# A change to a kernel

A Trainium2 kernel in raw Bass. Each change is traced through the code before it is run; then its result is given, and at the end why.

## The inputs

From the reference program:

~~~python
D_MODEL = 1024
BATCH = 1
SEQ = 256
DEPTH = 1
GRID_W = 64
CTX_LEN = 256
D_MIX = D_MODEL
GLA_WIDTH = D_MIX // 2
GLA_HEADS = 4
GLA_DV = GLA_WIDTH // GLA_HEADS
GLA_DK = GLA_DV // 2
GLA_QK = GLA_HEADS * GLA_DK
GATE_RANK = 16
GATE_NORMALIZER = 16.0
CHUNK = 64
CONV_WIDTH = D_MIX - GLA_WIDTH
CONV_K = 3
N_EXPERTS = 32
TOP_K = 4
D_FF = D_MODEL
SWIGLU_LIMIT = 7.0
SWIGLU_ALPHA = 1.702
MOE_BLOCK = 256
EPS = 1e-6
Q_END = GLA_QK
K_END = Q_END + GLA_QK
V_END = K_END + GLA_WIDTH
R_END = V_END + GLA_WIDTH
AF_END = R_END + GATE_RANK
AB_END = AF_END + GATE_RANK
B_END = AB_END + CONV_WIDTH
C_END = B_END + CONV_WIDTH
PROJ_WIDTH = C_END + CONV_WIDTH
PROJ_SPLITS = (Q_END, K_END, V_END, R_END, AF_END, AB_END, B_END, C_END)
kernel_name = 'hybrid_gla_shortconv_moe_dit'
_drawn_inputs = setup_inputs
def setup_inputs(seed: int = 0) -> dict:
    key = jax.random.key(seed)
    ks = jax.random.split(key, 23)
    def nrm(k, shape, scale):
        return jax.random.normal(k, shape, jnp.float32) * scale
    return {
        'x': nrm(ks[0], (BATCH, SEQ, D_MODEL), 1.0),
        'c': nrm(ks[1], (BATCH, D_MODEL), 1.0),
        'ctx': nrm(ks[2], (BATCH, CTX_LEN, D_MODEL), 1.0),
        'c_ctx': nrm(ks[3], (D_MODEL,), 1.0),
        'w_ada': nrm(ks[4], (DEPTH, D_MODEL, 6 * D_MODEL), D_MODEL ** -0.5),
        'b_ada': nrm(ks[5], (DEPTH, 6 * D_MODEL), 0.01),
        'norm1_w': 1.0 + nrm(ks[6], (DEPTH, D_MODEL), 0.02),
        'w_in': nrm(ks[7], (DEPTH, D_MODEL, PROJ_WIDTH), D_MODEL ** -0.5),
        'a_up_f': nrm(ks[8], (DEPTH, GATE_RANK, GLA_QK), GATE_RANK ** -0.5),
        'a_bias_f': nrm(ks[9], (DEPTH, GLA_QK), 0.5),
        'a_up_b': nrm(ks[10], (DEPTH, GATE_RANK, GLA_QK), GATE_RANK ** -0.5),
        'a_bias_b': nrm(ks[11], (DEPTH, GLA_QK), 0.5),
        'gla_norm_w': 1.0 + nrm(ks[12], (DEPTH, GLA_DV), 0.02),
        'conv_w': nrm(ks[13], (DEPTH, CONV_K, CONV_WIDTH), CONV_K ** -0.5),
        'w_out': nrm(ks[14], (DEPTH, D_MIX, D_MODEL), D_MIX ** -0.5),
        'norm2_w': 1.0 + nrm(ks[15], (DEPTH, D_MODEL), 0.02),
        'router_w': nrm(ks[16], (DEPTH, D_MODEL, N_EXPERTS), D_MODEL ** -0.5),
        'router_b': nrm(ks[17], (DEPTH, N_EXPERTS), 0.01),
        'w_gu': nrm(ks[18], (DEPTH, N_EXPERTS, D_MODEL, 2 * D_FF), D_MODEL ** -0.5),
        'b_gu': nrm(ks[19], (DEPTH, N_EXPERTS, 2 * D_FF), 0.01),
        'w_dn': nrm(ks[20], (DEPTH, N_EXPERTS, D_FF, D_MODEL), D_FF ** -0.5),
        'b_dn': nrm(ks[21], (DEPTH, N_EXPERTS, D_MODEL), 0.01),
        'final_norm_w': 1.0 + nrm(ks[22], (D_MODEL,), 0.02),
    }
def setup_inputs(seed=0):
    import zlib
    import numpy as np
    out = dict(_drawn_inputs(seed))
    spreads = {}
    factors = {'gla_norm_w': 10.329,
     'router_b': 11.22,
     'b_gu': 8.0,
     'b_dn': 29.017,
     'final_norm_w': 24.199,
     'norm2_w': 2.675}
    for name, (base, spread) in spreads.items():
        noise = np.random.default_rng([zlib.crc32(name.encode()), seed]).standard_normal(out[name].shape)
        drawn = base * np.exp(spread * noise) if base else spread * noise
        out[name] = jnp.asarray(drawn.astype(out[name].dtype))
    for name, factor in factors.items():
        out[name] = (out[name] * factor).astype(out[name].dtype)
    return out
~~~

## The kernel

This version passes the check below. Parts that the changes do not touch are left out, as marked.

~~~python
from contextlib import ExitStack
import concourse.bass as bass
from concourse import mybir
F32 = mybir.dt.float32
F32R = mybir.dt.float32r
BF16 = mybir.dt.bfloat16
I32 = mybir.dt.int32
U32 = mybir.dt.uint32
ALU = mybir.AluOpType
ACT = mybir.ActivationFunctionType
AX = mybir.AxisListType
P = 128
D = 1024
KC = D // P
NT = 512
SEQ = 256
GRID_W = 64
HEADS, DK, DV = 4, 64, 128
QK = HEADS * DK
GLA_W = HEADS * DV
CONV_W = D - GLA_W
RANK = 16
CH = 64
NCH = SEQ // CH
E = 32
TOPK = 4
FF = D
LIMIT, ALPHA, EPS = 7.0, 1.702, 1e-6
GATE_NORM = 16.0
# ... lines 30 to 33 left out
TOK = 64
ITEMS = E + (SEQ * TOPK - E) // TOK
GROUP = 4
GROUPS = -(-ITEMS // GROUP)
ICOLS = GROUPS * GROUP + 1
SLOTS = 6
GU, DN = 4, 2
SPLIT = 6
PIECE = SPLIT // 2
HI_BUFS = 3
WHOLE = KC - SPLIT
HEAD_TILES = ([("ada", NT * n) for n in range(5)]
# ... lines 46 to 49 left out
NHEAD = len(HEAD_TILES)
FIRST_SLOT = (-NHEAD) % SLOTS
def head_slot(t):
    return (t + FIRST_SLOT) % SLOTS
def head_nth(t):
    return sum(head_slot(u) == head_slot(t) for u in range(t))
LAST_JOB = ([f"ada{a}" for a in range(5)] + ["qk3", "v3", "r1", "c1", "x1", "b1"]
            + [f"ada{a}" for a in range(5, 10)] + ["wo01", "wo11", "ada10", "ada11"])
HEAD_USES = [sum(head_slot(t) == j for t in range(NHEAD)) for j in range(SLOTS)]
JOBS = {}
BANK_USES = [0] * 8
def add_job(name, bank):
    JOBS[name] = (bank, BANK_USES[bank])
    BANK_USES[bank] += 1
def plan_jobs():
# ... lines 65 to 67 left out
    def job(name, banks):
        n = turn.get(banks, 0)
        turn[banks] = n + 1
        add_job(name, banks[n % len(banks)])
# ... lines 72 to 75 left out
        for half in range(2):
# ... lines 77 to 94 left out
        for half in range(2):
# ... lines 96 to 110 left out
    job("ada9", (1, 0))
    for half in range(2):
        for t in range(2):
            job(f"wo{half}{t}", (4, 5, 6))
    for t in range(10, 12):
        job(f"ada{t}", (1, 0))
    for t in range(2):
        for half in range(2):
            job(f"h2T{t}{half}", (2, 3))
    job("logits", (7,))
    job("rank", (0,))
    job("turn", (1,))
    job("start", (7,))
    job("items", (2,))
    job("bias0", (3,))
    job("bias1", (4,))
def hybrid_layer(nc, x, c, ctx_tok, c_ctx, w_ada, b_ada, norm1_w, w_in, a_up_f, a_bias_f, a_up_b, a_bias_b,
                 gla_norm_w, conv_w, w_out, norm2_w, router_w, router_b, w_gu, b_gu, w_dn, b_dn,
                 final_norm_w, out):
    plan_jobs()
    with ExitStack() as stack:
        base = (nc.sbuf_base + 63) // 64 * 64
        cursor = [base]
        def at(name, shape, dt=F32, offset=None):
            n = 4
            for s in shape[1:]:
                n *= s
            if dt == BF16:
                n //= 2
            n = (n + 31) // 32 * 32
            o = cursor[0] if offset is None else offset
            if offset is None:
                cursor[0] += n
            return nc.alloc_sbuf_tensor_at(name, shape, dt, offset=o)
        ring = at("ring", [P, SLOTS, KC, NT])
        ring_lo = [at(f"ring_lo{j}", [P, KC, NT], F32R, offset=base + 4 * KC * NT * j) for j in range(SLOTS)]
        hn2_at = cursor[0]
# ... lines 148 to 152 left out
        bias_items = at("bias_items", [P, 16, ICOLS])
        item_pos = at("item_pos", [P, 2, ICOLS])
        item_w = at("item_w", [P, 2, ICOLS])
        ident = at("ident", [P, P])
        slot_no = at("slot_no", [P, 2, TOK])
        ones = at("ones", [P, P])
        fold = at("fold", [P, TOK])
        table = at("table", [1, ICOLS + 1], I32)
        eps_col = at("eps_col", [P, 1])
        one_col = at("one_col", [P, 1])
        loop_at = cursor[0]
        xs = at("xs", [P, KC, 2 * TOK], F32R)
        gu_rows = at("gu_rows", [P, GU * NT])
        act_st = at("act_st", [P, KC, 2 * TOK], F32R)
        parts_at = cursor[0]
        hn2_parts = at("hn2_parts", [P, 2, 3, D], BF16)
        w_hi = at("w_hi", [P, HI_BUFS, 2, PIECE, NT], F32R)
        ident_bf = at("ident_bf", [P, P], BF16)
        y_hi = at("y_hi", [P, D], F32R)
        y_lo = at("y_lo", [P, D], F32R)
        pick = at("pick", [P, 2, 2 * TOK], BF16)
        pick_w = at("pick_w", [P, 2, 2 * TOK])
        put = at("put", [P, SEQ], F32R)
        slot_w = at("slot_w", [P, 1])
        gu_b = at("gu_b", [P, 2, 4, TOK])
        gu_c = at("gu_c", [P, 2, 4, TOK])
        sig = at("sig", [P, 2, 2, TOK])
        gated = at("gated", [P, 2, 2, TOK])
        act_full = at("act_full", [P, 2, 2, TOK])
        assert cursor[0] <= nc.sbuf_usable_end, (cursor[0], nc.sbuf_usable_end)
        cursor[0] = loop_at
        hnT_at = cursor[0]
        hnT = at("hnT", [P, 2, KC, SEQ])
        st_at = cursor[0]
        assert parts_at == st_at
        states = at("states", [P, 4, NCH, DV])
        mod = at("mod", [P, 2, D])
        resid = at("resid", [P, 2, D], offset=cursor[0])
        g1_bc = at("g1_bc", [P, D])
        norm_bc = at("norm_bc", [P, D])
        bias_at = cursor[0]
        ada_bias = at("ada_bias", [P, 2, NT])
        v_at = cursor[0]
        v_rows = at("v_rows", [P, 4, GLA_W])
        k_ctx = at("k_ctx", [P, 2, QK])
        yT = at("yT", [P, KC, SEQ])
        gate_at = cursor[0]
        aT = at("aT", [2 * RANK, 2 * SEQ])
        up_blk = at("up_blk", [2 * RANK, 2 * QK])
        a_bias = at("a_bias", [P, 2 * QK])
        la_at = cursor[0]
        la = at("la", [P, 4, 2 * QK])
        cmix_at = cursor[0]
        c_mix = at("c_mix", [P, KC, 2, 64])
        call_at = cursor[0]
# ... lines 208 to 217 left out
        sums = at("sums", [P, 16])
        rstd = at("rstd", [P, 16])
        decay = at("decay", [P, 4, 2 * NCH])
        assert cursor[0] <= nc.sbuf_usable_end, (cursor[0], nc.sbuf_usable_end)
        x_mix = at("x_mix", [P, 4, D], offset=hn2_at)
        k_end = at("k_end", [P, 4, 2, QK], offset=hn2_at)
        ada_bias4 = at("ada_bias4", [P, 4, NT], offset=v_at)
        r_rows = at("r_rows", [P, 2, GLA_W], offset=h1_at)
        qk_rows = at("qk_rows", [P, 2, 2 * QK], offset=h1_at + 4096)
        q_dec = at("q_dec", [P, 4, SEQ], offset=la_at)
        k_inv = at("k_inv", [P, 4, SEQ], offset=la_at + 4096)
        scores = at("scores", [P, 2, HEADS, 2, CH], offset=cmix_at)
        conv_u = at("conv_u", [P, 4, SEQ], offset=hnT_at + 8192)
        conv_y = at("conv_y", [P, 4, SEQ], offset=hnT_at + 12288)
        o_rows = at("o_rows", [P, 2, GLA_W], offset=hnT_at + 8192)
        o_sq = at("o_sq", [P, 2, GLA_W], offset=hnT_at + 12288)
        keep = at("keep", [P, HEADS, 2, CH], offset=gate_at)
        scaled = at("scaled", [P, GLA_W], offset=gate_at + 2048)
        h2T = at("h2T", [P, KC, SEQ], offset=hnT_at)
        bgu_rows = at("bgu_rows", [E, 2 * FF], offset=hnT_at + 8192)
        bdn_rows = at("bdn_rows", [E, D], offset=hnT_at + 4096)
        r_w = at("r_w", [P, KC, E], offset=cmix_at)
        rt_at = cmix_at + 1024
        r_b = at("r_b", [P, E], offset=rt_at)
        logit = at("logit", [P, 2, E], offset=rt_at + 128)
        top = at("top", [P, 2, 8], offset=rt_at + 384)
        top_i = at("top_i", [P, 2, 8], U32, offset=rt_at + 448)
        top_f = at("top_f", [P, 2, TOPK], offset=rt_at + 512)
        soft = at("soft", [P, 2, TOPK], offset=rt_at + 544)
        soft_s = at("soft_s", [P, 2], offset=rt_at + 576)
        soft_r = at("soft_r", [P, 2], offset=rt_at + 608)
        w_top = at("w_top", [P, 2, TOPK], offset=rt_at + 640)
        sel = at("sel", [P, 2, E], offset=rt_at + 672)
        w_full = at("w_full", [P, 2, E], offset=rt_at + 928)
        pos = at("pos", [P, 2, E], offset=rt_at + 1184)
        e_no = at("e_no", [P, E], offset=rt_at + 1440)
        i_no = at("i_no", [P, ICOLS], offset=rt_at + 1568)
        i_no64 = at("i_no64", [P, ICOLS], offset=rt_at + 1792)
        limits = at("limits", [E, 3], offset=rt_at + 2016)
        more = at("more", [E, 3], offset=rt_at + 2048)
# ... lines 258 to 264 left out
        routeT = at("routeT", [E, 2, SEQ], offset=call_at + 2048)
# ... lines 266 to 270 left out
        bank = [stack.enter_context(nc.psum_tensor(f"bank{b}", [P, NT], F32)) for b in range(8)]
        acc = bank[0:4]
# ... lines 273 to 275 left out
        def sem(name):
            return stack.enter_context(nc.semaphore(name))
        def sems(name, n):
            return [sem(f"{name}{i}") for i in range(n)]
# ... lines 280 to 282 left out
        read = sems("bank_read", 8)
# ... lines 284 to 286 left out
        l_xres, l_norm2, l_router, l_bgu, l_bdn, l_fin, stored = (
            sem(n) for n in ("load_xres", "load_norm2", "load_router", "load_bgu", "load_bdn", "load_fin", "stored"))
        pool_step = sem("pool_step")
        step, at_step = [0], {}
        c_sigd, c_silud, c_ready = sem("c_sigmoid"), sem("c_silu"), sem("c_cols")
        ada_used = sem("ada_bias_used")
        mod_ready = sem("mod_ready")
        sq_done, rs_sqrt, rs_done, hn_step, hn_ready = (
            sem(n) for n in ("squares", "roots", "rstd_ready", "hn_scaled", "hn_ready"))
        z_step, e_step, ln_step, la_ready = (sem(n) for n in ("z_step", "exp_step", "ln_step", "la_ready"))
        k_ready, bx, qd_ready = sem("k_end_ready"), sem("b_exp"), sem("qk_decayed")
        conv_step, yconv, st_step, sc_zero = (
            sem(n) for n in ("conv_step", "y_conv", "state_step", "scores_zeroed"))
        o_step, o_sum, o_root, r_sig, r_silu, y_ready = (
            sem(n) for n in ("o_step", "o_sum", "o_root", "r_sigmoid", "r_silu", "y_rows"))
        h1_ready, h_sq, h_root, h_step, hn2_ready = (
            sem(n) for n in ("h1_ready", "h_sq", "h_root", "h_step", "hn2_ready"))
        rt, rt_exp, rt_sel, rt_pos, rt_own, rt_T, tab_ready, it_ready = (
            sem(n) for n in ("route_step", "route_exp", "selected", "positions", "owners", "routeT_ready",
                             "table_ready", "items_ready"))
        part_a, part_r, part_b, part_c = sem("part_0"), sem("part_0_rest"), sem("part_1"), sem("part_2")
        acc_open = sem("acc_open")
        hi_done, lo_done = sem("w_hi_done"), sem("w_lo_done")
        rows_out, folded = sem("gu_rows_out"), sem("folded")
        biased, gate_c, up_c, sig_done, gated_s, actf, acth, act_ready = (
            sem(n) for n in ("gu_biased", "gate_clamped", "up_clamped", "sigmoid", "gated", "act_full",
                                  "act_hi", "act_ready"))
        scattered, turned, put_ready, slot_w_ready = (
            sem(n) for n in ("scattered", "pick_turned", "put_ready", "slot_w_ready"))
        pick_ready, pickw_ready = sem("pick_ready"), sem("pick_w_ready")
        gathered, xs_hi_s, xs_ready = sem("gathered"), sem("xs_hi_ready"), sem("xs_ready")
        yhi_s, ylo_s = sems("y_hi_ready", 2), sems("y_lo_ready", 2)
        f_step, f_sq, f_root = sem("final_step"), sem("final_sq"), sem("final_root")
        def await_bank(eng, name):
            b, n = JOBS[name]
            if n:
                eng.wait_ge(read[b], n)
            return bank[b]
        def await_job(eng, name):
            b, n = JOBS[name]
            eng.wait_ge(full[b], n + 1)
            return bank[b]
        def after_job(eng, name):
            b, n = JOBS[name]
            eng.wait_ge(full[b], n + 1)
        def filled(ins, name):
            ins.then_inc(full[JOBS[name][0]], 1)
        def was_read(ins, name):
            ins.then_inc(read[JOBS[name][0]], 1)
        def after_read(eng, name):
            b, n = JOBS[name]
            eng.wait_ge(read[b], n + 1)
        def tok(g):
            return lambda k: hnT[:, g // 2, k, (g % 2) * P:(g % 2 + 1) * P]
        block = stack.enter_context(nc.Block())
        @block.sync
        def _(sp):
            source = {"ada": w_ada[0], "in": w_in[0], "out": w_out[0]}
            sp.dma_start(c_rows[0:KC, :], c[0].rearrange("(k p) -> k p", p=P)).then_inc(l_c, 16)
            sp.dma_start(c_rows[KC:2 * KC, :], c_ctx.rearrange("(k p) -> k p", p=P)).then_inc(l_c, 16)
            for t, (what, col) in enumerate(HEAD_TILES):
                j, n = head_slot(t), head_nth(t)
                if n:
                    after_job(sp, LAST_JOB[t - SLOTS])
                sp.dma_start(ring[:, j], source[what].rearrange("(k p) n -> p k n", p=P)[:, :, col:col + NT])\
                    .then_inc(landed[j], 16)
                if t in (1, 2):
                    half, src = t - 1, (x, ctx_tok)[t - 1]
                    sp.dma_start(x_mix[half * 64:half * 64 + 64], src[0].rearrange("(m p) n -> p m n", p=64))\
                        .then_inc(l_x, 16)
            for j in range(SLOTS):
                after_job(sp, LAST_JOB[NHEAD - SLOTS + j])
                w, col = (w_gu, NT * j) if j < GU else (w_dn, NT * (j - GU))
                sp.dma_start(ring[:, j], w[0, 0].rearrange("(k p) n -> p k n", p=P)[:, :, col:col + NT])\
                    .then_inc(landed[j], 16)
            sp.wait_ge(tab_ready, 1)
            n_items = sp.value_load(table[0:1, ICOLS:ICOLS + 1], min_val=1, max_val=ITEMS)
            with sp.Fori(0, GROUPS) as g:
                with sp.If(g * GROUP + 1 < n_items):
                    with sp.Fori(0, GROUP) as r:
                        i = sp.snap(g * GROUP + r + 1)
                        with sp.If(i < n_items):
                            e = sp.value_load(table[0:1, bass.ds(i, 1)], min_val=0, max_val=E - 1)
                            for j in range(SLOTS):
                                w = w_gu if j < GU else w_dn
                                col = NT * (j if j < GU else j - GU)
                                sp.wait_ge(used[j], i + 1)
                                sp.dma_start(ring[:, j], w[0][bass.ds(e, 1)].rearrange("e (k p) n -> p (e k) n", p=P)
                                             [:, :, col:col + NT]).then_inc(landed[j], 16)
            for j in range(SLOTS):
                sp.wait_ge(used[j], n_items + 1)
            sp.dma_start(fin_n[:, :], final_norm_w.partition_broadcast(P)).then_inc(l_fin, 16)
            for t in range(2):
                sp.wait_ge(f_step, 10 + 2 * t)
                sp.dma_start(out[0, t * P:(t + 1) * P, :], fin_y[:, t, :]).then_inc(stored, 16)
            sp.wait_ge(stored, 32)
        @block.gpsimd
        def _(pool):
            def made(ins, name=None):
                step[0] += 1
                ins.then_inc(pool_step, 1)
                pool.wait_ge(pool_step, step[0])
                if name:
                    at_step[name] = step[0]
            def select(view, op, base_, pattern, mult, fill):
                return pool.affine_select(out=view, in_=view, compare_op=op, fill=fill, base=base_,
                                          pattern=pattern, channel_multiplier=mult)
# ... lines 394 to 442 left out
            for t in range(6, 12):
# ... lines 444 to 446 left out
                if t == 8:
                    pool.wait_ge(y_ready, 2)
                    pool.dma_start(h1[:, :, :], x[0].rearrange("(t p) n -> p t n", p=P)).then_inc(l_xres, 16)
                    after_job(pool, "yT1")
                    pool.dma_start(bgu_rows[:, :], b_gu[0]).then_inc(l_bgu, 16)
            pool.wait_ge(ada_used, 10)
            pool.dma_start(r_w[:, :, :], router_w[0].rearrange("(k p) e -> p k e", p=P)).then_inc(l_router, 16)
            pool.dma_start(r_b[:, :], router_b[0].partition_broadcast(P)).then_inc(l_router, 16)
            exact = dict(allow_small_or_imprecise_dtypes=True)
            made(pool.iota(e_no[:, :], pattern=[[1, E]], base=0, channel_multiplier=0, **exact))
            made(pool.iota(i_no[:, :], pattern=[[1, ICOLS]], base=0, channel_multiplier=0, **exact))
            made(pool.iota(i_no64[:, :], pattern=[[TOK, ICOLS]], base=0, channel_multiplier=0, **exact))
            made(pool.iota(limits[:, :], pattern=[[TOK, 3]], base=TOK, channel_multiplier=0, **exact))
            made(pool.iota(e_col[:, :], pattern=[[0, 1]], base=0, channel_multiplier=1, **exact))
            made(pool.memset(below[:, :], 1.0))
            made(pool.memset(tri[:, :], 1.0))
            made(select(below[:, :], ALU.is_gt, 0, [[1, E]], -1, 0.0))
            made(select(tri[:, :], ALU.is_ge, 0, [[1, P]], -1, 0.0), "tables")
            after_job(pool, "logits")
            pool.dma_start(bdn_rows[:, :], b_dn[0]).then_inc(l_bdn, 16)
        @block.scalar
        def _(act):
            def copy(o, i):
                return act.activation(o, i, ACT.Copy)
            act.wait_ge(l_c, 32)
            act.activation(c_sig[:, :], c_rows[:, :], ACT.Sigmoid).then_inc(c_sigd, 1)
            act.wait_ge(l_x, 32)
            for m in range(4):
                act.activation(hnT[:, 0, 4 * (m % 2):4 * (m % 2) + 4, :], x_mix[:, m, :].rearrange("p (a b) -> p a b", a=4),
                               ACT.Square, accum_out=sums[:, m:m + 1]).then_inc(sq_done, 1)
                act.wait_ge(sq_done, m + 1)
            act.wait_ge(pool_step, at_step["ident"])
            act.activation(rstd[:, 0:4], sums[:, 0:4], ACT.Sqrt, bias=eps_col[:, 0:1], scale=1.0 / D)\
                .then_inc(rs_sqrt, 1)
            for m in range(4):
                for half in range(2):
                    ps = await_job(act, f"hnT{m}{half}")
                    src = ps[:, :].rearrange("p (k s t) -> p s k t", k=4, s=2)
                    for s in range(2):
                        ins = copy(hnT[:, s, 4 * half:4 * half + 4, m * 64:(m + 1) * 64], src[:, s])
                        if s:
                            was_read(ins, f"hnT{m}{half}")
            ps = await_job(act, "aa")
            was_read(copy(aT[:, :], ps[0:2 * RANK, :]), "aa")
            for g in range(4):
                ps = await_job(act, f"qk{g}")
                if g < 2:
                    was_read(copy(qk_rows[:, g, :], ps[:, :]), f"qk{g}")
# ... lines 495 to 499 left out
            for g in range(4):
                act.wait_ge(e_step, g + 1)
                act.activation(la[:, g, :], la[:, g, :], ACT.Ln, bias=one_col[:, 0:1]).then_inc(ln_step, 1)
            for g in range(4):
                ps = await_job(act, f"v{g}")
                was_read(copy(v_rows[:, g, :], ps[:, :]), f"v{g}")
            for g in range(4):
                ps = await_job(act, f"kp{g}")
                was_read(act.activation(k_end[:, g], ps[:, :].rearrange("p (d n) -> p d n", d=2), ACT.Exp), f"kp{g}")
            ps = await_job(act, "dec")
            was_read(act.activation(decay[:, :, :].rearrange("p d (g h) -> p d g h", g=4), ps[:, 0:32].rearrange("p (g dp h) -> p dp g h", g=4, dp=4),
                                    ACT.Exp), "dec")
            for t in range(2):
                ps = await_job(act, f"bT{t}")
                src = ps[:, :].rearrange("p (d t) -> p d t", d=4)
                if t == 0:
# ... lines 516 to 518 left out
            for t in range(2):
                ps = await_job(act, f"r{t}")
                was_read(copy(r_rows[:, t, :], ps[:, :]), f"r{t}")
            for half in range(2):
                ps = await_job(act, f"c{half}")
                was_read(copy(conv_u[:, 2 * half:2 * half + 2, :], ps[:, :].rearrange("p (f t) -> p f t", f=2)),
                         f"c{half}")
            for t in range(2):
                ps = await_job(act, f"oi{t}")
                if t == 0:
                    act.wait_ge(yconv, 2)
# ... lines 530 to 533 left out
            for t in range(2):
                act.activation(o_sq[:, t, :], r_rows[:, t, :], ACT.Sigmoid).then_inc(r_sig, 1)
            for t in range(2):
                ps = await_job(act, f"yT{t}")
                was_read(copy(yT[:, 0:4, t * P:(t + 1) * P], ps[:, :].rearrange("p (f t) -> p f t", f=4)), f"yT{t}")
            for t in range(2):
                act.wait_ge(h1_ready, 4)
                act.activation(hn2[:, t, :], h1[:, t, :], ACT.Square, accum_out=sums[:, 12 + t:13 + t])\
                    .then_inc(h_sq, 1)
            act.wait_ge(h_sq, 2)
            act.activation(rstd[:, 12:14], sums[:, 12:14], ACT.Sqrt, bias=eps_col[:, 0:1], scale=1.0 / D)\
                .then_inc(h_root, 1)
            for t in range(2):
                act.wait_ge(hn2_ready, t + 1)
                copy(hn2_parts[:, t, 0, :], hn2[:, t, :]).then_inc(part_a, 1)
                for half in range(2):
                    ps = await_job(act, f"h2T{t}{half}")
                    was_read(copy(h2T[:, 4 * half:4 * half + 4, t * P:(t + 1) * P],
                                  ps[:, :].rearrange("p (k t) -> p k t", k=4)), f"h2T{t}{half}")
            act.wait_ge(rt, 3)
            act.activation(soft[:, :, :], soft[:, :, :], ACT.Exp).then_inc(rt_exp, 1)
            for t in range(2):
                act.wait_ge(part_r, t + 1)
                copy(hn2_parts[:, t, 1, :], resid[:, t, :]).then_inc(part_b, 1)
            def biases_out(half):
                ps = await_job(act, f"bias{half}")
                was_read(copy(bias_items[:, 8 * half:8 * half + 8, :],
                              ps[:, 0:8 * ICOLS].rearrange("p (f i) -> p f i", f=8)), f"bias{half}")
            def xs_first():
                copy(xs[:, :, 0:TOK], gather_ps[:, :].rearrange("p (k m) -> p k m", k=KC)).then_inc(xs_hi_s, 1)
            def y_first(h):
                act.activation(y_hi[:, h * NT:(h + 1) * NT], mm[h][:, :], ACT.Copy, scale=slot_w[:, 0:1])\
                    .then_inc(yhi_s[h], 1)
            biases_out(0)
            act.wait_ge(gathered, 1)
            xs_first()
            biases_out(1)
            act.activation(sig[:, 0], gu_c[:, 0, 0:2, :], ACT.Sigmoid, scale=ALPHA)
            act.wait_ge(tab_ready, 1)
            n_items = act.value_load(table[0:1, ICOLS:ICOLS + 1], min_val=1, max_val=ITEMS)
            with act.Fori(0, GROUPS) as g:
                with act.If(g * GROUP < n_items):
                    with act.Fori(0, GROUP) as r:
                        i = act.snap(g * GROUP + r)
                        with act.If(i < n_items):
                            i4 = act.snap(i * GU)
                            def halve(j):
                                act.wait_ge(landed[j], 16 * (i + HEAD_USES[j] + 1))
                                b = (j - HI_BUFS) % SLOTS
                                act.wait_ge(used[b], i + (2 if j >= HI_BUFS else 1))
                                for p in range(2):
                                    k = WHOLE + p * PIECE
                                    copy(w_hi[:, j % HI_BUFS, p], ring[:, j, k:k + PIECE, :]).then_inc(hi_done, 1)
                            def rows(j):
                                act.wait_ge(used[j], i + 2)
                                copy(gu_rows[:, j * NT:(j + 1) * NT], mm[j % 2][:, :]).then_inc(rows_out, 1)
                            def sigmoid(j):
                                act.wait_ge(gate_c, i4 + j + 1)
                                act.activation(sig[:, j % 2], gu_c[:, j % 2, 0:2, :], ACT.Sigmoid, scale=ALPHA)\
                                    .then_inc(sig_done, 1)
# ... lines 594 to 608 left out
                            act.wait_ge(turned, i + 1)
                            copy(put[:, :], gather_ps[:, 0:SEQ]).then_inc(put_ready, 1)
                            copy(slot_w[:, :], gather_ps[:, SEQ:SEQ + 1]).then_inc(slot_w_ready, 1)
                            sigmoid(2)
                            halve(5)
# ... lines 614 to 621 left out
            y_first(1)
            act.activation(rstd_f[:, 0:2], eps_col[:, 0:1].broadcast_to([P, 2]), ACT.Sqrt).then_inc(f_sq, 1)
            act.wait_ge(f_sq, 1)
            for t in range(2):
# ... lines 626 to 632 left out
        def _(dve):
            dve.wait_ge(c_sigd, 1)
            dve.tensor_tensor(c_rows[:, :], c_rows[:, :], c_sig[:, :], ALU.mult).then_inc(c_silud, 1)
            ps = await_job(dve, "cT")
            dve.tensor_copy(c_mix[:, :, :, :], ps[:, 0:2 * KC].rearrange("p (s k) -> p k s", s=2)
                            .unsqueeze(3).broadcast_to([P, KC, 2, 64])).then_inc(c_ready, 1)
            was_read(dve.tensor_copy(c_all[:, :, :], ps[:, 0:KC].unsqueeze(2).broadcast_to([P, KC, P])), "cT")
            def landed_bias(t):
                if t < 4:
                    dve.wait_ge(l_bias4, 16)
                    return ada_bias4[:, t, :]
                dve.wait_ge(l_bias[t % 2], 16 * (t // 2 - 1))
                return ada_bias[:, t % 2, :]
            def ada_add(t, dst):
                ps = await_job(dve, f"ada{t}")
                was_read(dve.tensor_tensor(dst, ps[:, :], landed_bias(t), ALU.add), f"ada{t}")
                after_read(dve, f"ada{t}")
                dve.engine_nop().then_inc(ada_used, 1)
            def ada_scale(t, dst, cols):
                ps = await_job(dve, f"ada{t}")
                was_read(dve.scalar_tensor_tensor(out=dst, in0=ps[:, :], scalar=1.0, in1=landed_bias(t),
                                                  op0=ALU.add, op1=ALU.add), f"ada{t}")
                after_read(dve, f"ada{t}")
                ins = dve.tensor_tensor(dst, dst, norm_bc[:, cols], ALU.mult)
                ins.then_inc(ada_used, 1)
# ... lines 658 to 673 left out
            def zrow(g):
                return k_end[:, g].rearrange("p d n -> p (d n)")
            dve.wait_ge(l_abias, 32)
            for g in range(4):
                ps = await_job(dve, f"z{g}")
                was_read(dve.tensor_tensor(zrow(g), ps[:, :], a_bias[:, :], ALU.add), f"z{g}")
                after_read(dve, f"z{g}")
# ... lines 681 to 694 left out
            for t in range(2):
                ps = await_job(dve, f"qkT{t}")
                after_read(dve, f"bT{t}")
                dve.wait_ge(bx, t + 1)
# ... lines 699 to 710 left out
            for half in range(2):
                ps = await_job(dve, f"x{half}")
                after_read(dve, f"c{half}")
                u = conv_u[:, 2 * half:2 * half + 2, :]
# ... lines 715 to 730 left out
            for half in range(2):
                ps = await_job(dve, f"b{half}")
                was_read(dve.tensor_tensor(yT[:, 4 + 2 * half:6 + 2 * half, :],
                                           ps[:, :].rearrange("p (f t) -> p f t", f=2),
# ... lines 735 to 738 left out
            for s in range(7):
                for dp in range(4):
                    fwd = dp < 2
                    name = f"kvf{s}" if fwd else f"kvb{s}"
                    ps = await_job(dve, name)
                    kv = ps[:, dp % 2 * DV:(dp % 2 + 1) * DV]
                    if s < 4:
# ... lines 746 to 769 left out
            for t in range(2):
                for odd, name in enumerate((f"sce{t}", f"sco{t}")):
                    ps = await_job(dve, name)
                    was_read(dve.copy_predicated(
                        scores[:, t, odd:HEADS:2].rearrange("p h d t -> p h (d t)"),
# ... lines 775 to 777 left out
            for t in range(2):
                after_read(dve, f"oi{t}")
                for odd, name in enumerate((f"oe{t}", f"oo{t}")):
                    ps = await_job(dve, name)
                    dst = o_rows[:, t, :].rearrange("p (h v) -> p h v", h=HEADS)[:, odd:HEADS:2, :]
                    was_read(dve.tensor_tensor(dst, ps[:, 0:2 * DV].rearrange("p (h v) -> p h v", h=2), dst, ALU.add),
# ... lines 784 to 814 left out
            for half in range(2):
                cols = slice(half * NT, (half + 1) * NT)
                for t in range(2):
                    n = 2 * half + t
                    ps = await_job(dve, f"wo{half}{t}")
                    if n:
                        dve.wait_ge(h1_ready, n)
# ... lines 822 to 833 left out
            for t in range(2):
                dve.wait_ge(part_a, t + 1)
                dve.tensor_tensor(resid[:, t, :], hn2[:, t, :], hn2_parts[:, t, 0, :], ALU.subtract)\
                    .then_inc(part_r, 1)
            dve.tensor_copy(ident_bf[:, :], ident[:, :]).then_inc(part_r, 1)
            ada_add(10, g2_bc[:, 0:NT])
            ada_add(11, g2_bc[:, NT:2 * NT])
            dve.wait_ge(l_router, 32)
            ps = await_job(dve, "logits")
            was_read(dve.tensor_tensor(logit[:, :, :], ps[:, 0:2 * E].rearrange("p (t e) -> p t e", t=2),
                                       r_b[:, :].unsqueeze(1).broadcast_to([P, 2, E]), ALU.add), "logits")
# ... lines 845 to 876 left out
            dve.tensor_reduce(w_full[:, :, :], hot_w[:, :, :, :].rearrange("p t j e -> p t e j"), AX.X, ALU.add)\
                .then_inc(rt_pos, 1)
            ps = await_job(dve, "rank")
            dve.wait_ge(rt_sel, 1)
            dve.tensor_tensor(pos[:, :, :], ps[:, 0:2 * E].rearrange("p (t e) -> p t e", t=2), sel[:, :, :], ALU.mult)\
# ... lines 882 to 886 left out
            was_read(dve.tensor_scalar(tiles_e[:, :], tiles_e[:, :], 1.0, None, ALU.add), "rank")
            ps = await_job(dve, "start")
            after_read(dve, "rank")
            dve.tensor_copy(begin_e[:, 0:1], ps[0:E, 0:1]).then_inc(rt_own, 1)
            dve.tensor_tensor(begin_e[:, 1:2], ps[0:E, 0:1], tiles_e[:, :], ALU.add).then_inc(rt_own, 1)
            dve.tensor_scalar(begin_e[:, 2:3], ps[0:E, 0:1], float(TOK), None, ALU.mult).then_inc(rt_own, 1)
            dve.tensor_copy(table[0:1, ICOLS:ICOLS + 1], ps[0:1, 1:2]).then_inc(rt_own, 1)
            dve.wait_ge(rt_own, 4)
            dve.tensor_scalar(own[:, :], i_no[0:E, :], begin_e[:, 0:1], None, ALU.is_ge).then_inc(rt_own, 1)
            dve.wait_ge(rt_own, 5)
            dve.scalar_tensor_tensor(out=own[:, :], in0=i_no[0:E, :], scalar=begin_e[:, 1:2], in1=own[:, :],
                                     op0=ALU.is_lt, op1=ALU.mult).then_inc(rt_own, 1)
            ps = await_job(dve, "turn")
            dve.tensor_scalar(routeT[:, 0, :], ps[0:E, 0:SEQ], begin_e[:, 2:3], None, ALU.add).then_inc(rt_T, 1)
            was_read(dve.tensor_copy(routeT[:, 1, :], ps[0:E, SEQ:2 * SEQ]), "turn")
            for t in range(2):
                dve.wait_ge(part_b, t + 1)
                dve.tensor_tensor(hn2_parts[:, t, 2, :], resid[:, t, :], hn2_parts[:, t, 1, :], ALU.subtract)\
                    .then_inc(part_c, 1)
            ps = await_job(dve, "items")
            dve.tensor_copy(table[0:1, 0:ICOLS], ps[0:1, 4 * ICOLS:5 * ICOLS]).then_inc(tab_ready, 1)
            dve.tensor_tensor(item_pos[:, :, :], ps[:, 0:2 * ICOLS].rearrange("p (t i) -> p t i", t=2),
                              i_no64[:, :].unsqueeze(1).broadcast_to([P, 2, ICOLS]), ALU.subtract)\
                .then_inc(it_ready, 1)
            was_read(dve.tensor_copy(item_w[:, :, :], ps[:, 2 * ICOLS:4 * ICOLS].rearrange("p (t i) -> p t i", t=2)),
                     "items")
            dve.wait_ge(it_ready, 1)
            after_read(dve, "items")
            def make_picks(i):
                for t in range(2):
                    col = item_pos[:, t, bass.ds(i, 1)]
                    dve.tensor_scalar(pick[:, t, :], slot_no[:, :, :].rearrange("p a b -> p (a b)"), col, None,
                                      ALU.is_equal).then_inc(pick_ready, 1)
                    dve.tensor_scalar(pick_w[:, t, :], slot_no[:, :, :].rearrange("p a b -> p (a b)"), col,
                                      item_w[:, t, bass.ds(i, 1)], ALU.is_equal, ALU.mult).then_inc(pickw_ready, 1)
            dve.memset(gu_c[:, 0], 0.0)
            dve.memset(slot_w[:, :], 0.0).then_inc(slot_w_ready, 1)
            dve.memset(put[:, :].bitcast(F32), 0.0).then_inc(put_ready, 1)
            make_picks(0)
            def xs_second():
                dve.tensor_tensor(xs[:, :, TOK:2 * TOK], gather_ps[:, :].rearrange("p (k m) -> p k m", k=KC),
                                  xs[:, :, 0:TOK].bitcast(F32), ALU.subtract).then_inc(xs_ready, 1)
            def y_second(h):
                cols = slice(h * NT, (h + 1) * NT)
                dve.scalar_tensor_tensor(out=y_lo[:, cols], in0=mm[h][:, :], scalar=slot_w[:, 0:1],
                                         in1=y_hi[:, cols].bitcast(F32), op0=ALU.mult, op1=ALU.subtract)\
                    .then_inc(ylo_s[h], 1)
            dve.wait_ge(xs_hi_s, 1)
            xs_second()
            dve.wait_ge(tab_ready, 1)
            n_items = dve.value_load(table[0:1, ICOLS:ICOLS + 1], min_val=1, max_val=ITEMS)
            with dve.Fori(0, GROUPS) as g:
                with dve.If(g * GROUP < n_items):
                    with dve.Fori(0, GROUP) as r:
                        i = dve.snap(g * GROUP + r)
                        with dve.If(i < n_items):
                            i4 = dve.snap(i * GU)
                            i12 = dve.snap(i * 2 * SLOTS)
                            def rest(j, pieces=range(2)):
                                for p in pieces:
                                    k = WHOLE + p * PIECE
                                    dve.wait_ge(hi_done, i12 + 2 * j + p + 1)
                                    dve.tensor_tensor(ring_lo[j][:, k:k + PIECE, :], ring[:, j, k:k + PIECE, :],
                                                      w_hi[:, j % HI_BUFS, p].bitcast(F32), ALU.subtract).then_inc(lo_done, 1)
                            def clamp(j):
                                dve.wait_ge(folded, i4 + j + 1)
                                b = gu_b[:, j % 2]
                                dve.tensor_tensor(b, fold_ps[:, (j % 2) * 256:(j % 2) * 256 + 256]
                                                  .rearrange("p (f t) -> p f t", f=4),
                                                  bias_items[:, 4 * j:4 * j + 4, bass.ds(i, 1)].broadcast_to([P, 4, TOK]),
                                                  ALU.add).then_inc(biased, 1)
                                dve.wait_ge(biased, i4 + j + 1)
                                dve.tensor_scalar(gu_c[:, j % 2, 0:2, :], b[:, 0:2, :], LIMIT, None, ALU.min)\
                                    .then_inc(gate_c, 1)
                                dve.tensor_scalar(gu_c[:, j % 2, 2:4, :], b[:, 2:4, :], LIMIT, -LIMIT, ALU.min, ALU.max)\
                                    .then_inc(up_c, 1)
# ... lines 963 to 1023 left out
        def _(pe):
            def tile_landed(t):
                pe.wait_ge(landed[head_slot(t)], 16 * (head_nth(t) + 1))
            def product(ps, lhs, t, cols=slice(0, NT)):
                for k in range(KC):
                    ins = pe.matmul(ps, lhs(k), ring[:, head_slot(t), k, cols], start=(k == 0), stop=(k == KC - 1))
                return ins
# ... lines 1031 to 1036 left out
            def ada(a, lhs):
                t = HEAD_TILES.index(("ada", NT * a))
                tile_landed(t)
                ps = await_bank(pe, f"ada{a}")
                filled(product(ps[:, :], lhs, t), f"ada{a}")
# ... lines 1042 to 1207 left out
            pe.wait_ge(l_router, 32)
            ps = await_bank(pe, "logits")
            for t in range(2):
                for k in range(KC):
# ... lines 1212 to 1242 left out
            def gather():
                for k in range(KC):
                    for t in range(2):
                        for part in range(3):
                            ins = pe.matmul(gather_ps[:, k * TOK:(k + 1) * TOK], hn2_parts[:, t, part, k * P:(k + 1) * P],
                                            pick[:, t, 0:TOK], start=(t == 0 and part == 0),
                                            stop=(t == 1 and part == 2))
                ins.then_inc(gathered, 1)
            def scatter(last):
                for t in range(2):
                    for h in range(2):
                        for n, src in enumerate((y_hi, y_lo)):
                            ins = pe.matmul(acc[2 * t + h][:, :], put[:, t * P:(t + 1) * P],
                                            src[:, h * NT:(h + 1) * NT], start=False, stop=(last and n == 1),
                                            skip_group_check=True)
                    if last:
                        ins.then_inc(scattered, 1)
            def biases(half):
                ps = await_bank(pe, f"bias{half}")
                for n in range(8):
                    j, part = (8 * half + n) // 4, (8 * half + n) % 4
                    first = 2 * P * (2 * j + part % 2) + part // 2
                    ins = pe.matmul(ps[:, n * ICOLS:(n + 1) * ICOLS], bgu_rows[:, first:first + 2 * P - 1:2], own[:, :],
                                    start=True, stop=True)
                filled(ins, f"bias{half}")
            for j in range(SLOTS):
                pe.nop().then_inc(used[j], 1)
            pe.wait_ge(l_bgu, 16)
            biases(0)
            pe.wait_ge(pick_ready, 2)
            pe.wait_ge(part_c, 2)
            pe.wait_ge(part_r, 3)
            gather()
            biases(1)
            pe.wait_ge(l_bdn, 16)
            for name in ("rank", "turn", "items", "bias0", "ada10", "ada11"):
                after_read(pe, name)
            for t in range(2):
                for h in range(2):
                    ins = pe.matmul(acc[2 * t + h][:, :], routeT[:, 1, t * P:(t + 1) * P],
                                    bdn_rows[:, h * NT:(h + 1) * NT], start=True, stop=False, skip_group_check=True)
            ins.then_inc(acc_open, 1)
            pe.wait_ge(tab_ready, 1)
            after_read(pe, "bias1")
            n_items = pe.value_load(table[0:1, ICOLS:ICOLS + 1], min_val=1, max_val=ITEMS)
            with pe.Fori(0, GROUPS) as g:
                with pe.If(g * GROUP < n_items):
                    with pe.Fori(0, GROUP) as r:
                        i = pe.snap(g * GROUP + r)
                        with pe.If(i < n_items):
                            i4 = pe.snap(i * GU)
                            i12 = pe.snap(i * 2 * SLOTS)
                            def whole(j, lhs, chunks):
                                for k in chunks:
                                    pe.matmul(mm[j % 2][:, :], lhs[:, k, :].bitcast(F32), ring[:, j, k, :],
                                              start=(k == 0), stop=False)
                            def split(j, lhs):
                                for p in range(2):
                                    pe.wait_ge(lo_done, i12 + 2 * j + p + 1)
                                    if j == 4:
                                        pe.wait_ge(act_ready, i4 + 3 + p)
                                    for s in range(PIECE):
                                        k = WHOLE + p * PIECE + s
                                        for n, half in enumerate((w_hi[:, j % HI_BUFS, p, s, :], ring_lo[j][:, k, :])):
                                            ins = pe.matmul(mm[j % 2][:, :], lhs[:, k, :], half,
                                                            start=False, stop=(k == KC - 1 and n == 1))
                                ins.then_inc(used[j], 1)
                            def gate_up(j):
                                pe.wait_ge(landed[j], 16 * (i + HEAD_USES[j] + 1))
                                if j < 2:
                                    pe.wait_ge(ylo_s[j], i + 1)
                                else:
                                    pe.wait_ge(rows_out, i4 + j - 1)
                                whole(j, xs, range(WHOLE))
                                split(j, xs)
                            def fold_rows(j):
                                pe.wait_ge(rows_out, i4 + j + 1)
                                if j:
                                    pe.wait_ge(biased, i4 + j)
                                for part in range(4):
                                    first = 2 * P * (2 * j + part % 2) + part // 2
                                    col = (j % 2) * 256 + part * TOK
                                    ins = pe.matmul(fold_ps[:, col:col + TOK], gu_rows[:, first:first + 2 * P - 1:2],
                                                    fold[:, :], start=True, stop=True)
                                ins.then_inc(folded, 1)
# ... lines 1328 to 1332 left out
                            fold_rows(1)
                            pe.wait_ge(put_ready, i + 1)
                            pe.wait_ge(ylo_s[0], i + 1)
                            pe.wait_ge(ylo_s[1], i + 1)
# ... lines 1337 to 1346 left out
                            fold_rows(2)
                            gate_up(3)
                            pe.wait_ge(landed[4], 16 * (i + HEAD_USES[4] + 1))
                            pe.wait_ge(act_ready, i4 + 1)
                            whole(4, act_st, (0,))
                            fold_rows(3)
                            whole(4, act_st, range(1, WHOLE))
                            pe.wait_ge(pick_ready, 2 * i + 4)
                            pe.wait_ge(put_ready, i + 2)
                            pe.wait_ge(slot_w_ready, i + 2)
                            gather()
                            split(4, act_st)
                            pe.wait_ge(landed[5], 16 * (i + HEAD_USES[5] + 1))
                            whole(5, act_st, range(WHOLE))
                            split(5, act_st)
            pe.wait_ge(put_ready, n_items + 1)
            pe.wait_ge(ylo_s[0], n_items + 1)
            pe.wait_ge(ylo_s[1], n_items + 1)
            scatter(True)
_INS = ['x', 'c', 'ctx', 'c_ctx', 'w_ada', 'b_ada', 'norm1_w', 'w_in', 'a_up_f', 'a_bias_f', 'a_up_b', 'a_bias_b',
        'gla_norm_w', 'conv_w', 'w_out', 'norm2_w', 'router_w', 'router_b', 'w_gu', 'b_gu', 'w_dn', 'b_dn',
        'final_norm_w']
_OUTS = [((1, 256, 1024), 'float32')]
def kernel(**inputs):
    import numpy as _np
    import concourse.bacc as _bacc
    from concourse import mybir as _mybir
    from concourse.bass_utils import run_bass_kernel_spmd as _run
    nc = _bacc.Bacc("TRN2", target_bir_lowering=False, num_devices=1)
    arrays, args = {}, []
    for name in _INS:
        a = _np.ascontiguousarray(inputs[name])
        arrays[f"in_{name}_dram"] = a
        args.append(nc.dram_tensor(f"in_{name}_dram", a.shape, _mybir.dt.from_np(a.dtype), kind="ExternalInput").ap())
    for i, (shape, dtype) in enumerate(_OUTS):
        dt = _mybir.dt.from_np(_np.dtype(dtype))
        args.append(nc.dram_tensor(f"out_{i}_dram", shape, dt, kind="ExternalOutput").ap())
# ... lines 1384 to 1388 left out
~~~

## The check

Each version is built for the chip and then run in the instruction-level simulator with its race detector on. The run must end, and the outputs must be finite and agree with the reference within bounds. A version can fail by a data race, a semaphore race, a deadlock, NaN or inf, wrong values, a read of memory that it has not written, or a refusal by the build. The simulator fills memory that was never written with NaN and refuses most reads of bytes that still belong to an earlier tile.

## Change 1, to the kernel above

~~~diff
--- before.py
+++ after.py
@@ -172,7 +172,9 @@
         y_lo = at("y_lo", [P, D], F32R)
         pick = at("pick", [P, 2, 2 * TOK], BF16)
         pick_w = at("pick_w", [P, 2, 2 * TOK])
+        put_at = cursor[0]
         put = at("put", [P, SEQ], F32R)
+        zeros = at("zeros", [P, P], BF16, offset=put_at)
         slot_w = at("slot_w", [P, 1])
         gu_b = at("gu_b", [P, 2, 4, TOK])
         gu_c = at("gu_c", [P, 2, 4, TOK])
@@ -180,6 +182,7 @@
         gated = at("gated", [P, 2, 2, TOK])
         act_full = at("act_full", [P, 2, 2, TOK])
         assert cursor[0] <= nc.sbuf_usable_end, (cursor[0], nc.sbuf_usable_end)
+        loop_end = cursor[0]
         cursor[0] = loop_at
         hnT_at = cursor[0]
         hnT = at("hnT", [P, 2, KC, SEQ])
@@ -235,7 +238,8 @@
         scaled = at("scaled", [P, GLA_W], offset=gate_at + 2048)
         h2T = at("h2T", [P, KC, SEQ], offset=hnT_at)
         bgu_rows = at("bgu_rows", [E, 2 * FF], offset=hnT_at + 8192)
-        bdn_rows = at("bdn_rows", [E, D], offset=hnT_at + 4096)
+        bdn_rows = at("bdn_rows", [E, D], offset=hn2_at)
+        assert call_at + 2048 >= loop_end
         r_w = at("r_w", [P, KC, E], offset=cmix_at)
         rt_at = cmix_at + 1024
         r_b = at("r_b", [P, E], offset=rt_at)
@@ -305,7 +309,6 @@
             sem(n) for n in ("route_step", "route_exp", "selected", "positions", "owners", "routeT_ready",
                              "table_ready", "items_ready"))
         part_a, part_r, part_b, part_c = sem("part_0"), sem("part_0_rest"), sem("part_1"), sem("part_2")
-        acc_open = sem("acc_open")
         hi_done, lo_done = sem("w_hi_done"), sem("w_lo_done")
         rows_out, folded = sem("gu_rows_out"), sem("folded")
         biased, gate_c, up_c, sig_done, gated_s, actf, acth, act_ready = (
@@ -462,7 +465,8 @@
             made(pool.memset(tri[:, :], 1.0))
             made(select(below[:, :], ALU.is_gt, 0, [[1, E]], -1, 0.0))
             made(select(tri[:, :], ALU.is_ge, 0, [[1, P]], -1, 0.0), "tables")
-            after_job(pool, "logits")
+            after_job(pool, "h2T11")
+            pool.wait_ge(part_r, 2)
             pool.dma_start(bdn_rows[:, :], b_dn[0]).then_inc(l_bdn, 16)
         @block.scalar
         def _(act):
@@ -555,20 +559,16 @@
             for t in range(2):
                 act.wait_ge(part_r, t + 1)
                 copy(hn2_parts[:, t, 1, :], resid[:, t, :]).then_inc(part_b, 1)
-            def biases_out(half):
-                ps = await_job(act, f"bias{half}")
-                was_read(copy(bias_items[:, 8 * half:8 * half + 8, :],
-                              ps[:, 0:8 * ICOLS].rearrange("p (f i) -> p f i", f=8)), f"bias{half}")
             def xs_first():
                 copy(xs[:, :, 0:TOK], gather_ps[:, :].rearrange("p (k m) -> p k m", k=KC)).then_inc(xs_hi_s, 1)
             def y_first(h):
                 act.activation(y_hi[:, h * NT:(h + 1) * NT], mm[h][:, :], ACT.Copy, scale=slot_w[:, 0:1])\
                     .then_inc(yhi_s[h], 1)
-            biases_out(0)
+            act.activation(sums[:, 0:1], eps_col[:, 0:1], ACT.Sigmoid)
+            ps = await_job(act, "bias0")
+            was_read(copy(bias_items[:, 0:8, :], ps[:, 0:8 * ICOLS].rearrange("p (f i) -> p f i", f=8)), "bias0")
             act.wait_ge(gathered, 1)
             xs_first()
-            biases_out(1)
-            act.activation(sig[:, 0], gu_c[:, 0, 0:2, :], ACT.Sigmoid, scale=ALPHA)
             act.wait_ge(tab_ready, 1)
             n_items = act.value_load(table[0:1, ICOLS:ICOLS + 1], min_val=1, max_val=ITEMS)
             with act.Fori(0, GROUPS) as g:
@@ -933,6 +933,9 @@
                     .then_inc(ylo_s[h], 1)
             dve.wait_ge(xs_hi_s, 1)
             xs_second()
+            ps = await_job(dve, "bias1")
+            was_read(dve.tensor_copy(bias_items[:, 8:16, :], ps[:, 0:8 * ICOLS].rearrange("p (f i) -> p f i", f=8)),
+                     "bias1")
             dve.wait_ge(tab_ready, 1)
             n_items = dve.value_load(table[0:1, ICOLS:ICOLS + 1], min_val=1, max_val=ITEMS)
             with dve.Fori(0, GROUPS) as g:
@@ -1274,14 +1277,13 @@
             pe.wait_ge(part_r, 3)
             gather()
             biases(1)
-            pe.wait_ge(l_bdn, 16)
+            pe.wait_ge(put_ready, 1)
             for name in ("rank", "turn", "items", "bias0", "ada10", "ada11"):
                 after_read(pe, name)
-            for t in range(2):
-                for h in range(2):
-                    ins = pe.matmul(acc[2 * t + h][:, :], routeT[:, 1, t * P:(t + 1) * P],
-                                    bdn_rows[:, h * NT:(h + 1) * NT], start=True, stop=False, skip_group_check=True)
-            ins.then_inc(acc_open, 1)
+            for b in range(4):
+                for n in range(0, NT, P):
+                    pe.matmul(acc[b][:, n:n + P], zeros[:, :], ident_bf[:, :], start=True, stop=False,
+                              skip_group_check=True)
             pe.wait_ge(tab_ready, 1)
             after_read(pe, "bias1")
             n_items = pe.value_load(table[0:1, ICOLS:ICOLS + 1], min_val=1, max_val=ITEMS)
@@ -1359,6 +1361,11 @@
                             pe.wait_ge(landed[5], 16 * (i + HEAD_USES[5] + 1))
                             whole(5, act_st, range(WHOLE))
                             split(5, act_st)
+            pe.wait_ge(l_bdn, 16)
+            for t in range(2):
+                for h in range(2):
+                    pe.matmul(acc[2 * t + h][:, :], routeT[:, 1, t * P:(t + 1) * P], bdn_rows[:, h * NT:(h + 1) * NT],
+                              start=False, stop=False, skip_group_check=True)
             pe.wait_ge(put_ready, n_items + 1)
             pe.wait_ge(ylo_s[0], n_items + 1)
             pe.wait_ge(ylo_s[1], n_items + 1)
~~~

### Trace

1. The diff in order.
   - `zeros` (BF16 [P,P], 256 B) overlays `put` (1024 B), and `loop_end` is recorded.
   - `bdn_rows` moves from `hnT_at + 4096` to `hn2_at`, with an assert.
   - `acc_open` is removed.
   - Pool's load of `b_dn` now waits on `h2T11` and `part_r >= 2` instead of `logits`.
   - ACT loses `biases_out(1)` and the `sig` warm-up. It gains a Sigmoid into `sums[:, 0:1]`, and the bias0 copy is inlined.
   - DVE gains the bias1 evacuation after `xs_second()`.
   - PE opens `acc` with `zeros` x `ident_bf`. The four `routeT` x `bdn_rows` products move after the loop with `start=False`.

2. Does the assert hold? Both layouts meet at `parts_at == st_at` (16384 B after `loop_at` each way).
   - Loop side: 12288 + 36864 + 256 + 4096 + 4096 + 512 + 1024 + 1024 + 32 + 2048 + 2048 + 1024 + 1024 + 1024 = 67360.
   - Head side up to `call_at`: 8192 + 8192 + 4096 + 4096 + 4096 + 8192 + 2048 + 8192 + 2048 + 2048 + 2048 + 8192 + 4096 = 65536. Adding 2048 gives 67584.
   - 67584 >= 67360, so the assert passes with 224 B spare. `routeT` at `call_at + 2048` lies above every loop buffer and survives the loop.

3. Who writes `zeros` before PE reads it? `dve.memset(put[:, :].bitcast(F32), 0.0)` raises `put_ready` to 1, and PE waits `put_ready >= 1`. The 256 B read lie inside the 1024 B cleared, and all-zero bytes are zero in BF16. ACT rewrites `put` only after `turned >= i + 1`, which follows these matmuls on PE. `ident_bf` is the third `part_r` increment, and PE waited `part_r >= 3`. Both operands are BF16 in SBUF with an fp32 output, so they are legal. This closes.

4. Do four `start=True` matmuls in one bank break the sum? The Trainium skill's PSUM page says that `first_mm` clears the written bits, not the data, of the whole 2 KiB bank over the written quadrants. After n = 0, 128, 256, 384 only columns 384..511 have their bit set, while columns 0..383 hold 0.0 with clear bits. The first `start=False` scatter of [128,512] overwrites columns 0..383 and adds to zero in the rest. Both give the product and set every bit. Since `n_items >= 1`, the scatter calls and the final bias products then accumulate. The earlier readers of banks 0..3 are covered by the `after_read` list.

5. Is `bdn_rows` at `hn2_at` safe? The lines that allocate there (148 to 152) are left out. If it covers `hn2`, the printed readers are the ACT part copies and the DVE `resid` subtraction; the PE turns are left out. `h2T11` full covers PE; `part_r >= 2` covers DVE, and through `part_a` the ACT copies. Nothing printed reads `hn2` afterwards. `pe.wait_ge(l_bdn, 16)` precedes the new read. The address of `fin_n` is left out, so no finding can rest on it.

6. Is DVE's bias1 copy ordered for its consumers? `clamp` at j = 2, 3 waits for `folded` from PE, and PE passed `after_read(pe, "bias1")` before its loop. That wait is met only by this copy's increment of `read[4]`, so the RAW is covered. No cycle arises: DVE waits for `biases(1)`, which follows `gather()` and needs nothing later from DVE. The added Sigmoid writes an old statistics column from the already filled `eps_col`.

7. What went with the removed `biases_out(1)`? It contained `await_job(act, "bias1")`, ACT's only printed wait for PE's write of bank 4 ("bias1" is job `(4,)`). ACT now waits for `gathered`, runs `xs_first()`, waits for `tab_ready` and enters the loop. PE issues `gather()` with its `gathered` increment first and `biases(1)` after it, so `gathered >= 1` says nothing about bias1. `tab_ready` is raised by DVE earlier still.

8. Which loop buffer is bank 4? Lines 273 to 275 are left out. `acc` is banks 0..3, so bank 4 is `gather_ps`, `fold_ps` or one of `mm`.
   - It is not `gather_ps`: `biases(1)` would overwrite the gather before `xs_first` and `xs_second` had read it.
   - `mm` is read in trip 0 before any loop matmul writes it (step 9) and is scaled by a zeroed `slot_w`, so it must already be fully written and finite. The `wo` jobs filled banks 4, 5 and 6 whole.
   - Two of those three are `mm`, unless bank 7 was filled whole by unseen lines. Bank 4 as `mm[0]`, after `acc = bank[0:4]`, is the natural reading but is not printed.

9. Does ACT read `mm` early in trip 0? PE's `gate_up(0)` waits `ylo_s[0] >= 1`. Only `y_second(0)` raises that, after reading `y_hi` from `y_first(0)`. The printed DVE code before the loop has no `y_second`, so ACT must run `y_first(0)` in trip 0 before `gate_up(0)`. It reads all 512 columns of `mm[0]`; likewise `y_first(1)` precedes `gate_up(1)`.

10. Can a trip 0 wait order that read after `biases(1)`? `halve(0..2)` wait for `landed` and for `used[3..5] >= 1`. The `used` counts come from the `pe.nop()` increments placed before even `biases(0)`. `landed` depends on jobs up to `ada11`, also earlier. The trip's call sequence (594 to 608) is left out, but a natural `used[4] >= i + 1` is also met by those nops. So no printed line orders `y_first` after bias1's matmuls.

11. The bytes touched: ICOLS = 12 * 4 + 1 = 49, so bias1 writes columns 0..391 of bank 4. DVE then reads those columns while ACT may read all 512. The PE write against the ACT read is an unordered RAW hazard. The ACT and DVE reads are an unordered pair on one bank as well; the PSUM page says that any two different engines collide on one bank and quadrant, reads against reads included. Previously ACT's own bias1 copy stood before its loop and closed both. `after_read(pe, "bias1")` protects PE only.

12. Weighing: the layout, zero opening, written bits and moved bias operand close. The fault found is the lost order between ACT's dummy `y_first` read in trip 0 and bias1's write and DVE evacuation of bank 4. It comes ahead of any value fault, because `slot_w` is zero there and the value stays 0. The remaining doubt is the hidden bank assignment and the hidden ACT lines. The forecast is a data race on PSUM.

Verdict before the run: it fails with a data race (chance of passing: 33 in 100).

### Result

The version read memory that it had not written, or went out of bounds.

~~~text
RuntimeError: Attempt to read data for sbuf tensor zeros_80 (id: 37) accessed memory that's potentially conflicting with
  - put_79 (line 144, 
~~~

## Trying a fix

The message says that a read of `zeros` met bytes conflicting with `put_79`; its text after "line 144," is cut. Change 1 placed `zeros` at `put_at`, the first 256 B of `put`, and never wrote it by its own name. `dve.memset(put[:, :].bitcast(F32), 0.0)` gives those bytes to `put`; PE then reads `zeros[:, :]`. Step 3 counted cleared bytes, not their owner. A read through `zeros` needs an own write here, while `put` can stay zero for the first scatter. Separate storage would bring `loop_end` to 67616, past 67584. `gu_c[:, 0]` is already cleared by DVE at this point, and its printed reader went with the change, so `zeros` can take those bytes and that memset. Steps 7 to 11 name a second fault, likely if bank 4 is `mm[0]`: ACT lost its order after bias1, so it gets that wait too.

~~~diff
--- before.py
+++ after.py
@@ -173,10 +173,10 @@
         pick = at("pick", [P, 2, 2 * TOK], BF16)
         pick_w = at("pick_w", [P, 2, 2 * TOK])
-        put_at = cursor[0]
         put = at("put", [P, SEQ], F32R)
-        zeros = at("zeros", [P, P], BF16, offset=put_at)
         slot_w = at("slot_w", [P, 1])
         gu_b = at("gu_b", [P, 2, 4, TOK])
+        gu_c_at = cursor[0]
         gu_c = at("gu_c", [P, 2, 4, TOK])
+        zeros = at("zeros", [P, P], BF16, offset=gu_c_at)
         sig = at("sig", [P, 2, 2, TOK])
         gated = at("gated", [P, 2, 2, TOK])
@@ -570,4 +570,5 @@
             act.wait_ge(gathered, 1)
             xs_first()
+            after_read(act, "bias1")
             act.wait_ge(tab_ready, 1)
             n_items = act.value_load(table[0:1, ICOLS:ICOLS + 1], min_val=1, max_val=ITEMS)
@@ -920,5 +921,5 @@
                     dve.tensor_scalar(pick_w[:, t, :], slot_no[:, :, :].rearrange("p a b -> p (a b)"), col,
                                       item_w[:, t, bass.ds(i, 1)], ALU.is_equal, ALU.mult).then_inc(pickw_ready, 1)
-            dve.memset(gu_c[:, 0], 0.0)
+            dve.memset(zeros[:, :], 0.0)
             dve.memset(slot_w[:, :], 0.0).then_inc(slot_w_ready, 1)
             dve.memset(put[:, :].bitcast(F32), 0.0).then_inc(put_ready, 1)
~~~

`zeros` is now written by name before the memset that raises `put_ready`, for which PE waits. DVE rewrites `gu_c` only after `folded`, which follows the opening matmuls, and it writes each part before reading it. The layout keeps its 67360 B. The ACT wait closes no cycle: DVE needs only `xs_first` and `biases(1)` for its bias1 copy. What remains is the left-out placement of `hn2` and `fin_n` around `bdn_rows`, and any left-out reader of `gu_c`. Chance of passing: 79 in 100.

The patched version passed the check.

The run confirms a version with two edits at once: `zeros` cleared under its own name, and ACT's new wait. Neither was tested alone, and it was not run on a chip. The memset and the move satisfy the ownership rule; PE reads zeros as before. The wait rests on a guess that bank 4 is `mm[0]`. It gives up ACT's freedom to enter its loop before DVE's bias1 copy.

## Why change 1 failed

The check refuses most reads under one name while the bytes still belong to another tensor; this comes from the check's text. Here `put_ready` ordered that read after the write, and it was refused all the same. Before the change PE opened `acc` with `routeT` and `bdn_rows`, each filled under its own name. The new memset sits before the `put` memset on DVE, whose queue the Trainium skill's PSUM page gives as strict FIFO, so `put_ready` covers it.

On a chip the old bytes were already zero and ordered by `put_ready`, so by the code only the checker objects. The repair satisfies the ownership rule rather than correcting a value (chip not run).

The trace in hindsight. Step 3 went wrong. It asks "Who writes `zeros` before PE reads it?", answers with a memset of `put`, and ends "This closes." It never asked under which name the bytes were written. In the printed code `zeros` occurs as an allocation and as a matmul operand, never as a destination. Its byte counts and ordering hold.

Step 12 repeats the slip, counting the zero opening among what closes and ranking the bank race first. That race is not shown by the failing result. Step 8 admits that the bank of `mm[0]` is not printed, and step 10 leans on a "natural" wait that is not printed either. The patched version adds `after_read(act, "bias1")` before ACT's loop, so its clean run does not test the unordered pair that steps 7 to 11 describe. The concern is neither confirmed nor refuted.

The sums in step 2 recount correctly: 67360 against 67584.

To carry over. When a change lays a new tensor over another's bytes, check for each read of either tensor that the last write before it to the bytes it reads was made under the name that is read. Matching bytes and a semaphore do not satisfy this checker.
